# A change to a kernel

A Trainium2 kernel in Tile for eight cores. Each change is traced through the code before it is run; then its result is given, and at the end why.

## The inputs

From the reference program:

~~~python
D_MODEL = 1024
BATCH = 1
SEQ = 256
DEPTH = 2
N_MIXERS = 2
N_MEM = 256
HEAD_DIM = 64
MIX_WIDTH = D_MODEL
MEM_HEADS = 4
MEM_WIDTH = MEM_HEADS * HEAD_DIM
TOK_WIDTH = MIX_WIDTH - MEM_WIDTH
DIFF_HEADS = TOK_WIDTH // (2 * HEAD_DIM)
DIFF_V_DIM = 2 * HEAD_DIM
DIFF_WIDTH = DIFF_HEADS * DIFF_V_DIM
QK_A = DIFF_HEADS * 2 * HEAD_DIM
WIN_Q_HEADS = TOK_WIDTH // HEAD_DIM
WIN_GROUP = 3
WIN_KV_HEADS = WIN_Q_HEADS // WIN_GROUP
WIN_Q_WIDTH = WIN_Q_HEADS * HEAD_DIM
WIN_KV_WIDTH = WIN_KV_HEADS * HEAD_DIM
WIN_WIDTH = WIN_Q_WIDTH
WINDOW = 128
BLOCK = 128
D_FF = 2816
A_IN = 2 * QK_A + DIFF_WIDTH + MEM_WIDTH
B_IN = WIN_Q_WIDTH + 2 * WIN_KV_WIDTH + MEM_WIDTH
N_A = (DEPTH + 1) // 2
N_B = DEPTH // 2
DN_ALPHA = (2 * DEPTH) ** 0.25
DN_BETA = (8 * DEPTH) ** -0.25
LN_EPS = 1e-5
NEG = -1e30
kernel_name = 'hybrid_diffattn_swa_gqa_memory_macaron_deepnorm'
~~~

The reference program's inputs, by name, type and shape, before any split over the cores:

~~~text
x: bfloat16 [1, 256, 1024]
mem: bfloat16 [1, 256, 1024]
ffn1_w13: bfloat16 [2, 1024, 5632]
ffn1_w2: bfloat16 [2, 2816, 1024]
ln1_g: bfloat16 [2, 1024]
ln1_b: bfloat16 [2, 1024]
w_mem_kv: bfloat16 [2, 1024, 512]
w_out: bfloat16 [2, 1024, 1024]
ln2_g: bfloat16 [2, 1024]
ln2_b: bfloat16 [2, 1024]
ffn2_w13: bfloat16 [2, 1024, 5632]
ffn2_w2: bfloat16 [2, 2816, 1024]
ln3_g: bfloat16 [2, 1024]
ln3_b: bfloat16 [2, 1024]
a_w_in: bfloat16 [1, 1024, 2560]
a_lambda_q1: bfloat16 [1, 64]
a_lambda_k1: bfloat16 [1, 64]
a_lambda_q2: bfloat16 [1, 64]
a_lambda_k2: bfloat16 [1, 64]
a_subln_g: bfloat16 [1, 128]
b_w_in: bfloat16 [1, 1024, 1536]
b_sink: bfloat16 [1, 12]
~~~

## The kernel

This version passes the check below.

~~~python
import math
import numpy as np
import ml_dtypes
import concourse.bass as bass
from concourse import mybir
ALU = mybir.AluOpType
AF = mybir.ActivationFunctionType
BF = mybir.dt.bfloat16
F32 = mybir.dt.float32
FR = mybir.dt.float32r
HF = mybir.dt.float16
I32 = mybir.dt.int32
PE = mybir.EngineType.PE
D = 1024
FF = 2816
FS = FF // 8
ALPHA = 4.0 ** 0.25
EPS = 1e-5
EPS_LN = EPS / (ALPHA * ALPHA)
RS = (1.87661680, -1.25213725, 0.375520646)
NEG = -1e30
G8 = [list(range(8))]
def input_shard_spec():
    ax = ("core_a", "core_b", "hbm")
    return {"ffn1_w2": (None, ax, None), "ffn2_w2": (None, ax, None), "w_out": (None, ax, None)}
def _slopes(n):
    return 2.0 ** (-8.0 * np.arange(1, n + 1) / n)
def _const_table():
    t = np.zeros((8, 128, 8), np.float32)
    sa, sb = _slopes(6), _slopes(12)
    for c in range(8):
        unit = c < 6
        t[c, :, 0] = 1.0 if unit else 0.0
        t[c, :, 1] = 0.0 if unit else 1.0
        t[c, :, 2] = -8.0 * sa[c] if unit else 0.0
        t[c, :, 3] = -8.0 * sb[2 * c] if unit else 0.0
        t[c, :, 4] = -8.0 * sb[2 * c + 1] if unit else 0.0
        t[c, :, 5] = NEG if unit else 0.0
        t[c, :, 6] = EPS if unit else 1.0
    return t
def kernel(tc, ins, outs):
    nc = tc.nc
    ve, sc, gp, sy = nc.vector, nc.scalar, nc.gpsimd, nc.sync
    last = {}
    class pe:
        @staticmethod
        def matmul(*a, **k):
            last["pe"] = nc.tensor.matmul(*a, **k)
        @staticmethod
        def transpose(*a, **k):
            last["pe"] = nc.tensor.transpose(*a, **k)
    ctab = nc.inline_tensor(_const_table(), name="core_table")
    bd_d = nc.inline_tensor((np.kron(np.eye(16), np.ones((8, 8))) / 1024).astype(ml_dtypes.bfloat16), name="bd_tab")
    qi, ki = np.arange(128)[:, None, None] + 128 * np.arange(2)[None, :, None], np.arange(256)[None, None, :]
    dist_d = nc.inline_tensor(np.abs(qi - ki).astype(ml_dtypes.bfloat16), name="dist_tab")
    ident_d = nc.inline_tensor(np.eye(128).astype(ml_dtypes.bfloat16), name="ident_tab")
    from contextlib import ExitStack
    es = ExitStack()
    with es:
        wp = es.enter_context(tc.sbuf_pool(name="w", bufs=1))
        wk = es.enter_context(tc.sbuf_pool(name="wk", bufs=2))
        pp = es.enter_context(tc.psum_pool(name="pp", bufs=1))
        def T(shape, dt, name):
            return wp.tile(shape, dt, name=name)
        es.enter_context(tc.manual_schedule())
        def dep(ins_, key):
            tc.add_manual_dep(ins_.ins, last[key].ins.name, mybir.DependencyInfo(mybir.DependencyClass.Sync, mybir.DependencyReason.DATA), reason="pace")
        wz = T([128, 128], BF, "wz")
        ve.memset(wz[:], 0.0)
        def PS(shape, dt, tag, bufs):
            return pp.tile(shape, dt, name=tag, tag=tag, bufs=bufs)
        def fill(n):
            ps = PS([128, 128], F32, "m", 1)
            for _ in range(n):
                nc.tensor.matmul(ps[:], wz[:], wz[:], start=True, stop=True)
        x_nat = wp.tile([128, 2, D], BF, name="x_nat", tag="nat", bufs=1)
        ident = T([128, 128], BF, "ident")
        sc.dma_start(out=ident[:], in_=ident_d[:, :])
        sy.dma_start(out=x_nat[:, 0, :], in_=ins["x"][0, 0:128, :])
        sc.dma_start(out=x_nat[:, 1, :], in_=ins["x"][0, 128:256, :])
        fill(22)
        pid = nc.partition_id()
        is_mem = (pid + 2) // 8
        sc.preload_act_table_set("silu_and_others")
        cst = T([128, 8], F32, "cst")
        rows = T([128, 128], BF, "rows")
        lamv = T([128, 4, 64], BF, "lamv")
        sinkt = T([128, 16], BF, "sinkt")
        bdb = T([128, 128], BF, "bdb")
        bd = T([128, 128], FR, "bd")
        w13 = {}
        w2 = {}
        def load_ffn(l, n, ks=((0, 4), (4, 4))):
            src = ins[f"ffn{n}_w13"]
            t = wp.tile([128, 8, 768], BF, name=f"w13_{l}{n}", tag="w13", bufs=3)
            gp.memset(t[:, :, 352:384], 0.0)
            gp.memset(t[:, :, 736:768], 0.0)
            w13[l, n] = t
            u = wp.tile([128, 3, D], BF, name=f"w2_{l}{n}", tag="w2", bufs=3)
            w2[l, n] = u
            for k0, kp in ks:
                for j in range(2):
                    s = src[l, 128 * k0:128 * (k0 + kp), bass.ds(pid * FS + j * FF, FS)]
                    yield sy.dma_start(out=t[:, k0:k0 + kp, 384 * j:384 * j + FS], in_=s.rearrange("(k p) f -> p k f", p=128))
            s = ins[f"ffn{n}_w2"]
            yield sy.dma_start(out=u[:, 0:2, :], in_=s[l, 0:256, :].rearrange("(k p) d -> p k d", p=128))
            yield sy.dma_start(out=u[0:96, 2, :], in_=s[l, 256:352, :])
        def cols(src2d, off, n, out):
            return sy.dma_start(out=out, in_=src2d[:, bass.ds(off, n)].rearrange("(k p) f -> p k f", p=128))
        for _ in load_ffn(0, 1, ((0, 2), (2, 2), (4, 2), (6, 2))):
            pass
        gp.memset(rows[:], 0.0)
        gp.memset(sinkt[:], NEG)
        def load_rows():
            for i, nm in enumerate(["ln1_g", "ln2_g", "ln3_g", "ln1_b", "ln2_b", "ln3_b"]):
                gp.dma_start(out=rows[16 * i:16 * i + 16, :], in_=ins[nm][:, :].rearrange("l (c p) -> (l c) p", p=128))
            gp.dma_start(out=rows[96:97, :], in_=ins["a_subln_g"][:, :])
            gp.dma_start(out=cst[:], in_=ctab[bass.ds(pid, 1), :, :].rearrange("o p f -> (o p) f"))
        def load_small():
            for i, nm in enumerate(["a_lambda_q1", "a_lambda_k1", "a_lambda_q2", "a_lambda_k2"]):
                gp.dma_start(out=lamv[:, i, :], in_=ins[nm][0:1, :].broadcast_to([128, 64]))
            gp.dma_start(out=bdb[:], in_=bd_d[:, :])
            gp.dma_start(out=sinkt[:, 0:12], in_=ins["b_sink"][0:1, :].broadcast_to([128, 12]))
        wb, wob = {}, {}
        def load_mix(l):
            par = pid % 2
            src = ins["a_w_in" if l == 0 else "b_w_in"][0]
            q = wp.tile([128, 8, 128], BF, name=f"wq{l}", tag="wq", bufs=2)
            kv = [wp.tile([128, 8, 128], BF, name=f"w{c}{l}", tag=f"w{c}", bufs=2) for c in "kv"]
            wob[l] = wp.tile([128, D], BF, name=f"wob{l}", tag="wob", bufs=2)
            wb[l] = (q, *kv)
            offs = (pid * 128 + 768, pid * 128 + 1536) if l == 0 else ((pid // 3) * 128 + 768, (pid // 3) * 128 + 1024)
            mem_offs = (par * 128, par * 128 + 256)
            def kv_load(c):
                with tc.If(pid < 6) as br:
                    cols(src, offs[c], 128, kv[c][:])
                with br.Else():
                    cols(ins["w_mem_kv"][l], mem_offs[c], 128, kv[c][:])
            kv_load(0)
            yield None
            qoff = pid * 128 + is_mem * (1536 if l == 0 else 512)
            yield sy.dma_start(out=q[:, 0:2, :], in_=src[0:256, bass.ds(qoff, 128)].rearrange("(k p) f -> p k f", p=128))
            kv_load(1)
            yield None
            yield sy.dma_start(out=q[:, 2:8, :], in_=src[256:1024, bass.ds(qoff, 128)].rearrange("(k p) f -> p k f", p=128))
            yield sy.dma_start(out=wob[l][:], in_=ins["w_out"][l, :, :])
        def conv_mix(l):
            a = [pid % 3 // 2, ((pid + pid // 6) % 3 + 1) // 2]
            q, *kv = wb[l]
            ts = [q]
            for t in kv:
                n = wp.tile([128, 8, 128], BF, name="wx", bufs=2)
                for s in range(2):
                    gp.tensor_copy(n[:, :, 64 * s:64 * s + 64], t[:, :, bass.ds(a[s] * 64, 64)])
                ts.append(n)
            wb[l] = ts
        mem_nat = T([128, 2, D], BF, "mem_nat")
        for h in range(2):
            sy.dma_start(out=mem_nat[:, h, :], in_=ins["mem"][0, 128 * h:128 * h + 128, :])
        def later():
            yield from load_mix(0)
            yield from load_ffn(0, 2)
            yield from load_ffn(1, 1)
            yield from load_mix(1)
            yield from load_ffn(1, 2)
        later_it = later()
        next(later_it)
        def bulk(n):
            for _ in range(n):
                d = next(later_it, 0)
                if d not in (0, None) and "src" in last:
                    dep(d, "src")
        onesb = T([128, 128], BF, "onesb")
        ones128 = T([128, 128], BF, "ones128")
        dist = T([128, 2, 256], BF, "dist")
        biasA = T([128, 2, 256], F32, "biasA")
        biasB = [T([128, 2, 256], F32, f"biasB{s}") for s in range(2)]
        def zero_v(l):
            for b in range(2):
                gp.memset(vm[l, b][:], 0.0)
                gp.tensor_copy(v01[l, b][:], vm[l, b][:])
        def consts2():
            gp.tensor_scalar(biasA[:], dist[:], cst[:, 2:3], None, ALU.mult)
        def consts3():
            maskw = wk.tile([128, 2, 256], F32, name="maskw", tag="Sb", bufs=2)
            ve.tensor_scalar(maskw[:], dist[:], 128.5, cst[:, 5:6], ALU.is_gt, ALU.mult)
            for s in range(2):
                ve.scalar_tensor_tensor(biasB[s][:], dist[:], cst[:, 3 + s:4 + s], maskw[:], ALU.mult, ALU.add)
        xT0 = T([128, 8, 2, 128], BF, "xT0")
        xor_cur = [T([128, 16, 8], BF, f"xo_i{h}") for h in range(2)]
        epsc = T([128, 1], F32, "epsc")
        ve.memset(epsc[:], EPS_LN)
        ve.memset(onesb[:], 1.0 / 1024.0)
        ve.memset(ones128[:], 1.0 / 128.0)
        def x_T(h):
            for j in range(2):
                ps = PS([128, 4, 128], BF, *(("z", 2) if h == 0 else ("y", 2)))
                for k in range(4):
                    pe.transpose(ps[:, k, :], x_nat[:, h, 512 * j + 128 * k:512 * j + 128 * k + 128], ident[:])
                (ve.tensor_copy if j == 0 else sc.copy)(xT0[:, 4 * j:4 * j + 4, h, :], ps[:])
            ve.tensor_copy(xor_cur[h][:].rearrange("p t m -> p m t"), xT0[:, :, h, bass.ds(pid * 16, 16)])
            yield
        gb = T([128, 97], F32, "gb")
        def prep_gb():
            gbps = PS([128, 97], BF, "gu", 3)
            pe.transpose(gbps[:], rows[0:97, :], ident[0:97, 0:97])
            ve.tensor_copy(gb[:], gbps[:])
        def g_of(n, l):
            return gb[:, (n - 1) * 16 + l * 8:(n - 1) * 16 + l * 8 + 8]
        def b_of(n, l):
            return gb[:, 48 + (n - 1) * 16 + l * 8:48 + (n - 1) * 16 + l * 8 + 8]
        gA = T([128, 1], F32, "gA")
        nls = T([128, 1], F32, "nls")
        nsink = T([128, 2], F32, "nsink")
        psink = T([128, 2], F32, "psink")
        memT = T([128, 8, 256], BF, "memT")
        Sb1 = [T([128, 2, 257], F32, f"Sb1{h}") for h in range(2)]
        gx = T([128, 2, 16, 8], BF, "gx")
        GT = T([128, 2, 128], F32, "GT")
        identx = T([128, 129], BF, "identx")
        epsf = T([128, 2], F32, "epsf")
        epsr = T([128, 2], FR, "epsr")
        def prep_last1():
            gp.memset(epsf[:, 0:1], 0.0)
            gp.memset(epsf[:, 1:2], EPS_LN * 128)
            gp.tensor_copy(epsr[:], epsf[:])
            gp.tensor_copy(identx[:, 0:128], ident[:])
            gp.memset(identx[:, 128:129], 1.0)
            gp.tensor_copy(bd[:], bdb[:])
            for j, f in enumerate((g_of, b_of)):
                gp.tensor_copy(gx[:, j], f(3, 1).unsqueeze(1).broadcast_to([128, 16, 8]))
        def prep_last2():
            ps = PS([128, 2, 128], F32, "m", 1)
            for j in range(2):
                pe.matmul(ps[:, j, :], gx[:, j].rearrange("p t m -> p (t m)"), ident[:], start=True, stop=True)
            ve.tensor_copy(GT[:], ps[:])
        def prep_gA():
            gp.tensor_scalar(gA[:], gb[:, 96:97], 1.0 - lam_init, None, ALU.mult)
            gp.tensor_scalar(gA[:], gA[:], cst[:, 0:1], cst[:, 1:2], ALU.mult, ALU.add)
        lp = T([128, 2, 64], F32, "lp")
        lsum = T([128, 2], F32, "lsum")
        lam_init = 0.8 - 0.6 * math.exp(0.0)
        def prep_lam1():
            for i in range(2):
                ve.tensor_tensor(lp[:, i, :], lamv[:, 2 * i, :], lamv[:, 2 * i + 1, :], ALU.mult)
            ve.tensor_reduce(lsum[:], lp[:], mybir.AxisListType.X, ALU.add)
        lexp = T([128, 2], F32, "lex")
        def lex():
            sc.activation(lexp[:], lsum[:], AF.Exp)
        def prep_lam2():
            lamt = T([128, 1], F32, "lamt")
            gp.tensor_tensor(lamt[:], lexp[:, 1:2], lexp[:, 0:1], ALU.subtract)
            gp.tensor_scalar(lamt[:], lamt[:], lam_init, None, ALU.subtract)
            gp.tensor_scalar(nls[:], lamt[:], cst[:, 0:1], cst[:, 1:2], ALU.mult, ALU.add)
        def prep_sink():
            ve.tensor_copy(psink[:], sinkt[:, bass.ds(pid * 2, 2)])
            ve.tensor_scalar(nsink[:], psink[:], -1.0, None, ALU.mult)
            for h in range(2):
                ve.tensor_copy(Sb1[h][:, :, 256], nsink[:])
        def prep_mem():
            for h in range(2):
                ps = PS([128, 8, 128], BF, "y", 2)
                for k in range(8):
                    pe.transpose(ps[:, k, :], mem_nat[:, h, 128 * k:128 * k + 128], ident[:])
                ve.tensor_copy(memT[:, :, 128 * h:128 * h + 128], ps[:])
                yield
        km, vm, v01 = {}, {}, {}
        for l in range(2):
            for b in range(2):
                vm[l, b] = T([128, 2, 128], F32, f"vm{l}{b}")
                v01[l, b] = T([128, 2, 128], HF, f"v01_{l}{b}")
        def mem_kv(l):
            ps = PS([128, 256], F32, "gu", 3)
            for k in range(8):
                pe.matmul(ps[:], wb[l][1][:, k, :], memT[:, k, :], start=k == 0, stop=k == 7)
            yield
            km[l] = T([128, 256], F32, f"km{l}")
            sc.activation(km[l][:], ps[:], AF.Copy, scale=cst[:, 1:2])
            for b in range(2):
                ps = PS([128, 128], F32, "gu", 3)
                for k in range(8):
                    pe.matmul(ps[:], memT[:, k, 128 * b:128 * b + 128], wb[l][2][:, k, :], start=k == 0, stop=k == 7)
                t = vm[l, b]
                sc.activation(t[:, 0, 0:64], ps[:, 0:64], AF.Copy, scale=cst[:, 1:2])
                sc.activation(t[:, 1, 64:128], ps[:, 64:128], AF.Copy, scale=cst[:, 1:2])
                yield
        NST = 6
        rz, xg = {}, {}
        for i in range(3):
            for h in range(2):
                rz[i, h] = rz[i + 3, h] = T([128, 8, 16, 8], BF, f"rz{i}{h}")
                xg[i, h] = xg[i + 3, h] = T([128, 8, 16, 8], HF, f"xg{i}{h}")
        ofin = [T([128, 128], BF, f"ofin{h}") for h in range(2)]
        og = [T([128, D], BF, f"og{h}") for h in range(2)]
        shared = [t[:] for t in (*[rz[i, h] for i in range(3) for h in range(2)], *[xg[i, h] for i in range(3) for h in range(2)], *og)]
        cc = es.enter_context(tc.collective(replica_groups=G8, shared_outs=shared, sems=24))
        sem_next = iter(range(24))
        load_rows()
        load_small()
        gp.dma_start(out=dist[:], in_=dist_d[:, :, :])
        def a2a(dst, src, n):
            s = cc.sems[next(sem_next)]
            inc = cc.remote_dma_broadcast_einops(dst[:].rearrange("p r t m -> p r (t m)"), src[:].rearrange("p r t m -> p r (t m)"), remote_sem=s, rearrange="R p S f -> S p R f")
            cc.wait_inc(s, inc, acquire=[dst[:]])
            bulk(n)
        def ag(dst, src, n):
            s = cc.sems[next(sem_next)]
            inc = cc.remote_dma_broadcast_einops(dst[:].rearrange("p r t m -> p r (t m)"), src[:].rearrange("p t m -> p (t m)"), remote_sem=s, repeat="R p f -> S p R f")
            cc.wait_inc(s, inc, acquire=[dst[:]])
            bulk(n)
        def xmov(i):
            return lambda h, k: xg[i, h][:].rearrange("p r t m -> p (r t) m")[:, :, k]
        def evac_y(i, h, ps2, scale, act_only):
            stg = wk.tile([128, 8, 16, 8], BF, name="stg")
            for j in range(2):
                dst = stg[:].rearrange("p r t m -> p m (r t)")[:, 4 * j:4 * j + 4, :]
                if j == 1 or (h == 1 and act_only and i == 2):
                    last["src"] = sc.activation(dst, ps2[j][:], AF.Copy, scale=scale)
                else:
                    ve.tensor_scalar(dst, ps2[j][:], scale, None, ALU.mult)
            a2a(rz[i, h], stg, loads_after[i, h, 0])
        def ffn_first():
            W, U = w13[0, 1], w2[0, 1]
            hT = [wk.tile([128, 3, 128], BF, name="hT") for h in range(2)]
            gus = [[PS([128, 2, 128], F32, *t) for t in tags] for tags in ([("gu", 3)] * 3, [("z", 2), ("z", 2), ("m", 1)])]
            def w13_part(h, k0):
                for k in range(k0, k0 + 2):
                    for f in range(3):
                        for j in range(2):
                            pe.matmul(gus[h][f][:, j, :], W[:, k, 384 * j + 128 * f:384 * j + 128 * f + 128], xT0[:, k, h, :], start=k == 0 and j == 0, stop=k == 7 and j == 1)
            def elems(h):
                for f in range(3):
                    e = wk.tile([128, 128], F32, name="e", bufs=6)
                    g, u = gus[h][f][:, 0, :], gus[h][f][:, 1, :]
                    sc.activation(e[:], g, AF.Silu)
                    ve.tensor_tensor(hT[h][:, f, :], e[:], u, ALU.mult)
            w13_part(0, 0)
            yield
            for h, k0 in ((1, 0), (0, 2), (1, 2), (0, 4), (0, 6)):
                w13_part(h, k0)
            elems(0)
            w13_part(1, 4)
            w13_part(1, 6)
            elems(1)
            sc.preload_act_table_set("natural_log_exp_and_others")
            yield
            for h in range(2):
                ys = [PS([128, 4, 128], F32, *(("y", 2) if h == 0 else ("gu", 3))) for _ in range(2)]
                for f in range(3):
                    r = 128 if f < 2 else 96
                    for m in range(8):
                        pe.matmul(ys[m // 4][:, m % 4, :], U[0:r, f, 128 * m:128 * m + 128], hT[h][0:r, f, :], start=f == 0 and m % 4 == 0, stop=f == 2 and m % 4 == 3)
                evac_y(0, h, ys, 0.5 / ALPHA, True)
                yield
        def ffn(i, l, n, h, hold=None, held=(2,)):
            mov = xmov(i - 1)
            W, U = w13[l, n], w2[l, n]
            hT = wk.tile([128, 3, 128], BF, name="hT")
            gus = [PS([128, 2, 128], F32, "gu", 3) for f in range(3)]
            def elem(f, hold=None):
                e = wk.tile([128, 128], F32, name="e", bufs=6)
                g, u = gus[f][:, 0, :], gus[f][:, 1, :]
                sc.activation(e[:], g, AF.Silu)
                ops = [
                    lambda: ve.tensor_tensor(hT[:, f, :], e[:], u, ALU.mult),
                ]
                if hold is None:
                    for o in ops:
                        o()
                else:
                    hold.extend(ops)
            if True:
                for f in range(3):
                    for j in range(2):
                        for k in range(8):
                            pe.matmul(gus[f][:, j, :], W[:, k, 384 * j + 128 * f:384 * j + 128 * f + 128], mov(h, k), start=k == 0, stop=k == 7)
                        if j == 0:
                            yield
                    elem(f, hold if f in held else None)
                    yield
                if hold is not None and hold:
                    for o in hold:
                        o()
                    hold.clear()
            ys = [PS([128, 4, 128], F32, "y", 2) for _ in range(2)]
            for f in range(3):
                r = 128 if f < 2 else 96
                for m in range(8):
                    pe.matmul(ys[m // 4][:, m % 4, :], U[0:r, f, 128 * m:128 * m + 128], hT[0:r, f, :], start=f == 0 and m % 4 == 0, stop=f == 2 and m % 4 == 3)
                if f == 1:
                    yield
            evac_y(i, h, ys, 0.5 / ALPHA, True)
            yield
        def ln(i, l, n, h, hold=None, on_act=True, first=0, fine=False):
            def slot(k):
                if hold and k >= first:
                    hold.pop(0)()
            zs = PS([128, 160], F32, "z", 2)
            z = zs[:, 0:128]
            z3 = z.rearrange("p (t m) -> p t m", m=8)
            st = zs[:, 128:160]
            for s in range(8):
                pe.matmul(z, ident[:], rz[i, h][:, s, :, :].rearrange("p t m -> p (t m)"), start=s == 0, stop=False)
            pe.matmul(z, ident[:], xor_cur[h][:].rearrange("p t m -> p (t m)"), start=False, stop=True)
            zz = wk.tile([128, 2, 16, 8], BF, name="zz")
            sc.activation(zz[:, 1], z3, AF.Square)
            sc.copy(zz[:, 0], z3)
            yield
            for m in range(8):
                pe.matmul(st, onesb[:], zz[:, :, :, m], start=m == 0, stop=m == 7)
            y2 = wk.tile([128, 16], F32, name="y2")
            sc.activation(y2[:], st[:, 0:16], AF.Square)
            yield
            mv = wk.tile([128, 16], F32, name="mv")
            ve.tensor_copy(mv[:], st[:, 0:16])
            if fine:
                yield
            mean = mv[:]
            rstd = wk.tile([128, 16], F32, name="rstd")
            var = wk.tile([128, 16], F32, name="var")
            c = wk.tile([128, 16, 8], F32, name="cz")
            bc = lambda t: t.unsqueeze(2).broadcast_to([128, 16, 8])
            if on_act:
                ve.tensor_tensor(var[:], st[:, 16:32], y2[:], ALU.subtract)
            else:
                ve.scalar_tensor_tensor(var[:], st[:, 16:32], EPS_LN, y2[:], ALU.add, ALU.subtract)
            gg = g_of(n, l).unsqueeze(1).broadcast_to([128, 16, 8])
            bb = b_of(n, l).unsqueeze(1).broadcast_to([128, 16, 8])
            if on_act:
                sc.activation(rstd[:], var[:], AF.Ln, bias=epsc[:, 0:1])
                sc.activation(rstd[:], rstd[:], AF.Exp, scale=-0.5)
                if fine:
                    yield
                ve.tensor_tensor(c[:], z3, bc(mean), ALU.subtract)
                if fine:
                    yield
                ve.tensor_tensor(c[:], c[:], gg, ALU.mult)
                if fine:
                    yield
                ve.tensor_tensor(c[:], c[:], bc(rstd[:]), ALU.mult)
                if fine:
                    yield
            else:
                ve.tensor_tensor(c[:], z3, bc(mean), ALU.subtract)
                gp.tensor_tensor(c[:], c[:], gg, ALU.mult)
                ve.tensor_scalar(rstd[:].bitcast(I32), var[:].bitcast(I32), -0.5, float(0x5F3759DF), ALU.mult, ALU.add)
                slot(0)
                ve.tensor_tensor(y2[:], rstd[:], var[:], ALU.mult)
                slot(1)
                ve.tensor_tensor(y2[:], y2[:], rstd[:], ALU.mult)
                q2 = wk.tile([128, 16], F32, name="q2")
                ve.scalar_tensor_tensor(q2[:], y2[:], RS[1] / RS[2], y2[:], ALU.add, ALU.mult)
                ve.scalar_tensor_tensor(c[:], c[:], RS[2], bc(rstd[:]), ALU.mult, ALU.mult)
                slot(2)
                ve.scalar_tensor_tensor(c[:], bc(q2[:]), RS[0] / RS[2], c[:], ALU.add, ALU.mult)
                slot(3)
            xb = T([128, 16, 8], HF, f"xb{i}{h}")
            xsrc = ve.tensor_tensor(xb[:], c[:], bb, ALU.add)
            xor_cur[h] = xb
            while hold:
                hold.pop(0)()
            yield
            last["src"] = xsrc
            if i < NST - 1:
                ag(xg[i, h], xb, loads_after[i, h, 1])
            yield
        qT = {l: T([128, 256], HF, f"qT{l}") for l in range(2)}
        kT = {l: T([128, 256], HF, f"kT{l}") for l in range(2)}
        def proj(i, l, h):
            mov = xmov(i - 1)
            hs = slice(128 * h, 128 * h + 128)
            for j, dst in ((1, kT[l]), (0, qT[l])):
                ps = PS([128, 128], F32, "gu", 3)
                for k in range(8):
                    pe.matmul(ps[:], wb[l][j][:, k, :], mov(h, k), start=k == 0, stop=k == 7)
                if j == 0:
                    sc.copy(dst[:, hs], ps[:])
                else:
                    ve.scalar_tensor_tensor(dst[:, hs], ps[:], cst[:, 0:1], km[l][:, hs], ALU.mult, ALU.add)
                yield
            ps = PS([128, 128], F32, "gu", 3)
            for k in range(8):
                pe.matmul(ps[:], mov(h, k), wb[l][2][:, k, :], start=k == 0, stop=k == 7)
            yield
            v = v01[l, h]
            if l == 0:
                ve.scalar_tensor_tensor(v[:], ps[:].unsqueeze(1).broadcast_to([128, 2, 128]), cst[:, 0:1], vm[l, h][:], ALU.mult, ALU.add)
            else:
                for s in range(2):
                    cs = slice(64 * s, 64 * s + 64)
                    ve.scalar_tensor_tensor(v[:, s, cs], ps[:, cs], cst[:, 0:1], vm[l, h][:, s, cs], ALU.mult, ALU.add)
            yield
        def attn(i, l, h):
            hs = slice(128 * h, 128 * h + 128)
            nm = wk.tile([128, 2], F32, name="nm")
            sm = wk.tile([128, 2], F32, name="sm")
            P = wk.tile([128, 2, 260], HF, name="P")
            Sb = Sb1[h] if l == 1 else wk.tile([128, 2, 256], F32, name="Sb", tag="Sb", bufs=2)
            nk = 257 if l == 1 else 256
            S = [PS([128, 256], F32, *(("gu", 3) if h == 0 else ("z", 2))) for s in range(2)]
            for s in range(2):
                ss = slice(64 * s, 64 * s + 64)
                pe.matmul(S[s][:], qT[l][ss, hs], kT[l][ss, :], start=True, stop=True)
            for s in range(2):
                bias = biasA[:, h, :] if l == 0 else biasB[s][:, h, :]
                init = 3e38 if l == 0 else nsink[:, s:s + 1]
                ve.tensor_tensor_reduce(Sb[:, s, 0:256], S[s][:], bias, -0.125, init, ALU.add, ALU.min, nm[:, s:s + 1])
                sc.activation(P[:, s, 0:nk], Sb[:, s, :], AF.Exp, bias=nm[:, s:s + 1], scale=-1.0, accum_out=sm[:, s:s + 1])
            yield
            rc = wk.tile([128, 2], F32, name="rc")
            ve.reciprocal(rc[:], sm[:])
            dg = wk.tile([128, 2, 128], HF, name="dg")
            for s in range(2):
                if l == 0 and s == 1:
                    ve.tensor_scalar(dg[:, s, :], ident[:], rc[:, s:s + 1], nls[:, 0:1], ALU.mult, ALU.mult)
                else:
                    ve.tensor_scalar(dg[:, s, :], ident[:], rc[:, s:s + 1], None, ALU.mult)
            yield
            PTs = wk.tile([128, 2, 2, 128], HF, name="PTs")
            for s in range(2):
                PT = PS([128, 2, 128], F32, *(("y", 2) if h == 0 else ("gu", 3)))
                for kb in range(2):
                    pe.matmul(PT[:, kb, :], P[:, s, 128 * kb:128 * kb + 128], dg[:, s, :], start=True, stop=True)
                (ve.tensor_copy if s == 1 and h == 1 else sc.copy)(PTs[:, s], PT[:])
            yield
            oT = PS([128, 128], F32, "z", 2)
            for s in range(2):
                for kb in range(2):
                    pe.matmul(oT[:], v01[l, kb][:, s, :], PTs[:, s, kb, :], start=s + kb == 0, stop=s + kb == 2)
            of = wk.tile([128, 128], HF, name="of")
            if l == 0:
                sq = wk.tile([128, 128], BF, name="sq")
                sc.activation(sq[:], oT[:], AF.Square)
                ve.tensor_scalar(of[:], oT[:], gA[:, 0:1], None, ALU.mult)
                yield
                ms = PS([128, 128], F32, *(("gu", 3) if h == 0 else ("z", 2)))
                pe.matmul(ms[:], ones128[:], sq[:], start=True, stop=True)
                rr = wk.tile([128, 128], HF, name="rr")
                rl = wk.tile([128, 128], F32, name="rl")
                sc.activation(rl[:], ms[:], AF.Ln, scale=cst[:, 0:1], bias=cst[:, 6:7])
                sc.activation(rr[:], rl[:], AF.Exp, scale=-0.5)
                yield
            else:
                (sc.copy if h == 0 else ve.tensor_copy)(of[:], oT[:])
                yield
                yield
            ys = [PS([128, 4, 128], F32, *(("y", 2) if h == 0 else ("gu", 3))) for _ in range(2)]
            for m in range(8):
                pe.matmul(ys[m // 4][:, m % 4, :], wob[l][:, 128 * m:128 * m + 128], of[:], start=True, stop=True)
            yield
            if l == 0:
                stg = wk.tile([128, 8, 16, 8], BF, name="stg")
                rb = rr[:].unsqueeze(1).broadcast_to([128, 4, 128])
                y1 = wk.tile([128, 4, 128], HF, name="y1")
                dst = stg[:].rearrange("p r t m -> p m (r t)")
                sc.activation(y1[:], ys[1][:], AF.Copy, scale=1.0 / ALPHA)
                ve.scalar_tensor_tensor(dst[:, 0:4, :], ys[0][:], 1.0 / ALPHA, rb, ALU.mult, ALU.mult)
                last["src"] = ve.tensor_tensor(dst[:, 4:8, :], y1[:], rb, ALU.mult)
                a2a(rz[i, h], stg, loads_after[i, h, 0])
            else:
                evac_y(i, h, ys, 1.0 / ALPHA, False)
            yield
        def ln_last(i, h):
            zs = PS([128, 132], F32, "z", 2)
            z, z1 = zs[:, 0:128], zs[:, 0:129]
            for s in range(8):
                pe.matmul(z1, rz[i, h][:, s, :, :].rearrange("p t m -> p (t m)"), identx[:], start=s == 0, stop=False)
            pe.matmul(z1, xor_cur[h][:].rearrange("p t m -> p (t m)"), identx[:], start=False, stop=True)
            sq = wk.tile([128, 128], F32, name="lsq")
            ss = wk.tile([128, 2], FR, name="lss")
            with nc.allow_low_precision(reason="the sum is rounded once, to fp32r, for the matmul"):
                sc.activation(sq[:], z, AF.Square, accum_out=ss[:, 1:2])
            sc.copy(ss[:, 0:1], zs[:, 128:129])
            yield
            st = PS([128, 2], F32, "gu", 3)
            pe.matmul(st[:], bd[:], epsr[:], start=True, stop=False)
            pe.matmul(st[:], bd[:], ss[:], start=False, stop=True)
            yield
            mean = wk.tile([128, 1], F32, name="lmean")
            nv = wk.tile([128, 1], F32, name="lnv")
            rstd = wk.tile([128, 1], F32, name="lrstd")
            c = wk.tile([128, 128], F32, name="lc")
            ve.tensor_scalar(nv[:], st[:, 0:1], st[:, 0:1], -1.0, ALU.mult, ALU.mult)
            ve.tensor_copy(mean[:], st[:, 0:1])
            sc.activation(rstd[:], st[:, 1:2], AF.Ln, bias=nv[:, 0:1])
            sc.activation(rstd[:], rstd[:], AF.Exp, scale=-0.5)
            ve.scalar_tensor_tensor(c[:], z, mean[:, 0:1], GT[:, 0], ALU.subtract, ALU.mult)
            last["fin"] = ve.scalar_tensor_tensor(ofin[h][:], c[:], rstd[:, 0:1], GT[:, 1], ALU.mult, ALU.add)
            s = cc.sems[next(sem_next)]
            inc = cc.remote_dma_broadcast_einops(og[h][:], ofin[h][:], remote_sem=s, repeat="R (t m) p -> S (R t) (m p)", sizes={"t": 16, "m": 8})
            cc.wait_inc(s, inc, acquire=[og[h][:]])
            yield
            od = sy.dma_start(out=outs[0][0, 128 * h:128 * h + 128, :], in_=og[h][:])
            if h == 0:
                dep(od, "fin")
            yield
        def go(g, n=99):
            for _ in range(n):
                if next(g, 0) == 0:
                    break
        la_n = [[0, 0, 3, 8], [0, 0, 0, 3], [3, 0, 0, 4], [1, 0, 0, 5], [0] * 4, [0] * 4]
        loads_after = {(i, h, x): la_n[i][2 * h + x] for i in range(6) for h in range(2) for x in range(2)}
        go(x_T(0))
        go(x_T(1))
        fill(2)
        hold = []
        fb = ffn_first()
        go(fb)
        pm = prep_mem()
        zero_v(0)
        for l in range(2):
            i = 3 * l
            la = ln(i, l, 1, 0, fine=l == 0)
            lb = ln(i, l, 1, 1, fine=l == 0)
            mk = mem_kv(l)
            if l == 0:
                pass
            else:
                conv_mix(1)
                go(fb, 6)
                sc.preload_act_table_set("natural_log_exp_and_others")
            go(fb)
            if l == 0:
                go(pm, 1)
                prep_gb()
                go(la, 1)
                go(pm)
                go(la, 1)
                go(lb, 1)
                go(la, 4)
                go(lb, 1)
                go(mk, 1)
                go(lb, 2)
                go(la, 1)
                go(lb, 1)
                go(la, 1)
                go(lb, 1)
                go(la)
                consts2()
                go(lb, 2)
                prep_lam1()
                go(mk, 1)
                lex()
                go(mk)
            else:
                go(la, 1)
                go(mk, 1)
                go(la, 2)
                go(lb, 1)
                go(la)
                go(lb, 2)
                go(mk)
            go(mk)
            go(lb)
            if l == 0:
                prep_lam2()
                prep_gA()
                prep_last1()
                zero_v(1)
            pa, pb = proj(i + 1, l, 0), proj(i + 1, l, 1)
            aa, ab = attn(i + 1, l, 0), attn(i + 1, l, 1)
            if l == 0:
                go(pa, 2)
                go(pb, 2)
                go(aa, 1)
            else:
                go(pa)
                fill(4)
                go(pb, 2)
                go(aa, 1)
            go(ab, 1)
            go(pa, 1)
            go(pb, 1)
            fill(16 if l else 8)
            go(aa, 1)
            go(pa, 1)
            go(pb, 1)
            go(aa, 1)
            fill(6)
            go(ab, 1)
            go(aa, 1)
            go(ab, 1)
            if l == 0:
                go(aa, 3)
                fill(4)
                go(ab, 1)
                go(ab, 2)
                fill(6)
                go(ab)
            else:
                go(aa)
                go(ab, 1)
                fill(4)
                go(ab)
            if l == 0:
                prep_sink()
            else:
                fill(4)
            la, lb = ln(i + 1, l, 2, 0), ln(i + 1, l, 2, 1)
            hold = []
            fa, fb = ffn(i + 2, l, 2, 0), ffn(i + 2, l, 2, 1, hold=hold if l == 0 else None)
            go(la, 1)
            fill(8)
            go(la)
            fill(8)
            go(lb, 1)
            fill(8)
            go(lb)
            sc.preload_act_table_set("silu_and_others")
            fill(14)
            go(fa)
            if l == 0:
                consts3()
                prep_last2()
            la = ln(i + 2, l, 3, 0, hold, False)
            if l == 0:
                go(fb, 4)
                go(la, 1)
                go(fb, 1)
                go(la, 1)
                go(fb, 1)
                go(la, 1)
                go(fb, 1)
                go(la)
                go(fb)
            else:
                la = ln_last(i + 2, 0)
                go(fb, 6)
                sc.preload_act_table_set("natural_log_exp_and_others")
                go(fb)
                go(la, 1)
            fill(16 if l == 0 else 6)
            if l == 0:
                ha, hold = [], []
                lb = ln(i + 2, l, 3, 1, ha, False, 2)
                fa, fb = ffn(i + 3, 1, 1, 0, hold=ha, held=(0, 1)), ffn(i + 3, 1, 1, 1)
                go(fa, 1)
                go(lb, 1)
                go(fa, 1)
                go(lb, 1)
                go(fa, 2)
                go(lb)
                go(fa)
            else:
                lb = ln_last(i + 2, 1)
                go(la, 2)
                go(lb, 3)
                go(la)
                go(lb)
~~~

## The check

Each version is built for the chip and then run in the instruction-level simulator with its race detector on. The run must end, and the outputs must be finite and agree with the reference within bounds. A version can fail by a data race, a semaphore race, a deadlock, NaN or inf, wrong values, a read of memory that it has not written, or a refusal by the build. The simulator fills memory that was never written with NaN and refuses most reads of bytes that still belong to an earlier tile. Tile gives a tile its slot at its first write; tiles of one tag take their slots in the order in which the code first writes them, while other ready work may be reordered; a deadlock over slots is found when the kernel is built. The race detector takes semaphore waits and drains, with what follows from them, as order. Queue order serves between TensorE's matmuls and transposes, except in the row-tile case below; on another engine it does not order a compute instruction's write after an earlier compute instruction's read, whatever the distance. It also counts as data races, when nothing orders them, two engines on one PSUM bank and 32-partition quadrant, reads included; two matmuls from different row tiles of one tiling mode into one bank and quadrant; and two Pool instructions in which different Q7 cores both read or both write the same 16 partitions, the cores being counted from each operand's start partition. A wait on an engine's compute instruction covers its earlier compute instructions. Most reads of SBUF or PSUM bytes last written under another tensor's name are refused, padding included.

## Change 1, to the kernel above

~~~diff
--- before.py
+++ after.py
@@ -442,17 +442,11 @@
                     yield
             else:
                 ve.tensor_tensor(c[:], z3, bc(mean), ALU.subtract)
-                gp.tensor_tensor(c[:], c[:], gg, ALU.mult)
-                ve.tensor_scalar(rstd[:].bitcast(I32), var[:].bitcast(I32), -0.5, float(0x5F3759DF), ALU.mult, ALU.add)
+                gp.tensor_scalar(rstd[:], var[:], -0.5, None, ALU.pow)
                 slot(0)
-                ve.tensor_tensor(y2[:], rstd[:], var[:], ALU.mult)
-                slot(1)
-                ve.tensor_tensor(y2[:], y2[:], rstd[:], ALU.mult)
-                q2 = wk.tile([128, 16], F32, name="q2")
-                ve.scalar_tensor_tensor(q2[:], y2[:], RS[1] / RS[2], y2[:], ALU.add, ALU.mult)
-                ve.scalar_tensor_tensor(c[:], c[:], RS[2], bc(rstd[:]), ALU.mult, ALU.mult)
+                ve.tensor_tensor(c[:], c[:], gg, ALU.mult)
                 slot(2)
-                ve.scalar_tensor_tensor(c[:], bc(q2[:]), RS[0] / RS[2], c[:], ALU.add, ALU.mult)
+                ve.tensor_tensor(c[:], c[:], bc(rstd[:]), ALU.mult)
                 slot(3)
             xb = T([128, 16, 8], HF, f"xb{i}{h}")
             xsrc = ve.tensor_tensor(xb[:], c[:], bb, ALU.add)
~~~

### Trace

1. The diff has one hunk, in the `else` branch (`on_act=False`) of `ln`.
   - Removed: the Pool multiply of `c` by `gg`, the VectorE bit-trick seed of `rstd`, two `y2` products, tile `q2`, two `scalar_tensor_tensor` on `c`, and `slot(1)`.
   - Added: `gp.tensor_scalar(rstd[:], var[:], -0.5, None, ALU.pow)`, `ve.tensor_tensor(c, c, gg, mult)`, `ve.tensor_tensor(c, c, bc(rstd), mult)`.
   - Buffers: `rstd`, `var`, `c` (SBUF, F32, tags of their names, bufs 2). No PSUM bank, semaphore index or matmul changes.

2. Who runs the branch? `la = ln(i + 2, l, 3, 0, hold, False)` and `lb = ln(i + 2, l, 3, 1, ha, False, 2)`. With l=1, `la` is replaced by `ln_last` before any step, so only i=2, h=0 and h=1 with l=0 run it: two executions.

3. Values. `var` is `(st[:,16:32] + EPS_LN) - y2`, with `y2` the square of the mean: variance plus epsilon, from `scalar_tensor_tensor(var, st, EPS_LN, y2, ALU.add, ALU.subtract)`. The old chain gave an approximation of var^-0.5: seed r, t = r·r·var, then r·RS[2]·(t² + RS[1]/RS[2]·t + RS[0]/RS[2]). At t=1 this is 1.8766 − 1.2521 + 0.3755 = 1.0000. So the old `c` was (z−mean)·g·rstd. The new one is (z−mean)·g·var^-0.5, the same quantity, exact to rounding. Can var be zero or negative, giving NaN under pow? The activations are of order one after normalisation, and bf16 rounding of `zz` is far below variance near 1. This closes: the old bit trick needed positive var too.

4. Is `pow` legal on Pool with an immediate? Operands are SBUF only: `var` is a `wk` tile, `rstd` a `wk` tile, both F32 [128,16]. PSUM is not touched, so the GpSimd restriction is met. The passing code has Pool `tensor_scalar` with `ALU.mult`, `ALU.subtract` and None as second scalar, so the form is accepted. Whether `ALU.pow` is taken on Pool the Trainium skill does not say; Pool runs software on Q7 cores, and a power in software is plausible. A residual risk of refusal stays.

5. First write and slots. `rstd`, `var`, `c` are still requested in the same order. First writes: `var` on VectorE, `c` on VectorE, `rstd` now on Pool. Each tag has its own rotation of 2, and `rstd` instances are still first written in call order: la then lb. `q2` was used only here; its tag vanishes, freeing space. `y2` is first written by ScalarE, read by the `var` line, and no longer rewritten, so its later release is only earlier.

6. Could the slot hold deadlock? The third `rstd` waits for the first's readers, the last of which is `ve.tensor_tensor(c, c, bc(rstd))`, issued earlier in trace. No cycle: Pool waits on VectorE's `var`, VectorE's third op waits on Pool's `rstd`, and the order of issue follows the trace.

7. Do the slots matter? For `la`, `hold` is the list bound before the branch. In l=0 `fb` is built with that same `hold`, `held=(2,)`: one op appended at f=2. For `fb` `go(fb,4)` reaches f=1's second yield, `go(fb,1)` runs f=2 j=0, the next `go(fb,1)` runs f=2 j=1 and `elem(2, hold)`, appending the multiply. `la` has three `go(la,1)`... and `go(la)` continues.
   Sequence: fb 4, la to yield 1, fb 5, la to yield 2, fb 6 (append), la to yield 3 (`fine` false; this segment holds mv, the branch and xb). `slot(0)` with first=0 pops the one op; `slot(2)`, `slot(3)` find it empty. Then fb continues with `hold` empty and goes on to `ys`. hT f=2 is written before it is read.

8. For `lb`, `ha`, first=2, `held=(0,1)`. `go(fa,1)` runs f=0 j=0; `go(lb,1)`; `go(fa,1)` runs f=0 j=1 and appends; `go(lb,1)`; `go(fa,2)` runs all of f=1, appending a second; `go(lb)` meets `slot(0)` (k<2, skipped), `slot(2)` pops one, `slot(3)` pops the second. `while hold` drains any rest. Dropping `slot(1)` loses nothing: it was skipped here and empty in step 7.

9. Races. `rstd` Pool write to VectorE read, and `var` VectorE write to Pool read, are cross-engine pairs that Tile tracks. Does the Pool write split cores? Partitions 0–127 in and out, core k on 16k..16k+15, so neighbours share no partitions across cores. The multiply by `gg` leaves Pool, removing a handoff of `c`. In this branch `z3` in PSUM is still read only by the first subtraction; `gg` slices `gb` on VectorE, and its multiply has no PSUM input.

10. `xsrc` is still the add, and `last["src"]` points to it, so pacing holds. Weighing: the riskiest new access is the Pool `pow` on `var`, closed by `var` being written in SBUF by the preceding VectorE line. What stays open is only whether the builder and simulator take `ALU.pow` there. The forecast is a pass.

Verdict before the run: it passes the check (chance of passing: 85 in 100).

### Result

The version was refused by the build.

~~~text
AssertionError: tensor_scalar on nc.gpsimd: op0=pow and op1=bypass must each be one of bypass, add, subtract, mult, max, min, is_equal, is_gt, is_ge, is_le, is_lt, the Pool engine's TENSOR_SCALAR op set (neuron-cc: NCC_IXCG966 "Instruction engine check failed (Pool)"; a bit-vector op pair is a Vector-engine-only form there, NCC_IBIR766). not_equal and the bit-vector ops run on nc.vector.tensor_scalar; divide, pow, mod and abs_max on neither engine's tensor_scalar
~~~

## Trying a fix

The message refuses op0=pow with op1=bypass on nc.gpsimd. Only one printed call matches: change 1's `gp.tensor_scalar(rstd[:], var[:], -0.5, None, ALU.pow)`, where None becomes bypass. Step 4 left this question open. The listed Pool set holds add, subtract, mult, max, min and comparisons; pow is on neither engine's tensor_scalar, so moving the call to VectorE would be refused too. A repair can supply var^-0.5 from accepted operations before `c` is multiplied by `bc(rstd[:])`. The former seed and the polynomial in t = r·r·var do so: RS sums to about 1.0000 at t = 1. Completing `rstd` itself, with the polynomial on Pool, keeps the change's two plain VectorE multiplies of `c`. Ln and Exp on ScalarE would instead call for another activation table between Silu calls.

~~~diff
--- before.py
+++ after.py
@@ -443,5 +443,12 @@
             else:
                 ve.tensor_tensor(c[:], z3, bc(mean), ALU.subtract)
-                gp.tensor_scalar(rstd[:], var[:], -0.5, None, ALU.pow)
+                ve.tensor_scalar(rstd[:].bitcast(I32), var[:].bitcast(I32), -0.5, float(0x5F3759DF), ALU.mult, ALU.add)
+                gp.tensor_tensor(y2[:], rstd[:], var[:], ALU.mult)
+                gp.tensor_tensor(y2[:], y2[:], rstd[:], ALU.mult)
+                q2 = wk.tile([128, 16], F32, name="q2")
+                gp.tensor_scalar(q2[:], y2[:], RS[2], RS[1], ALU.mult, ALU.add)
+                gp.tensor_tensor(q2[:], q2[:], y2[:], ALU.mult)
+                gp.tensor_scalar(q2[:], q2[:], RS[0], None, ALU.add)
+                gp.tensor_tensor(rstd[:], rstd[:], q2[:], ALU.mult)
                 slot(0)
                 ve.tensor_tensor(c[:], c[:], gg, ALU.mult)
~~~

Every Pool operation is now mult or add on SBUF operands that start at partition 0, so each Q7 core keeps its own partitions. The seed stays in the VectorE form that passed, and the result matches the old approximation to rounding. `q2` returns with two buffers for two executions, the space of the passing kernel. The remaining risk is the longer Pool chain and its handoffs of `rstd`, `var` and `y2`, which Tile tracks as dependencies. Chance of passing: 91 in 100.

The patched version passed the check.

The run confirms that the build takes the patched lines and that the values stay within bounds; the patched version was not run on a chip. The patch cures the fault. It keeps the `gg` multiply and the last multiply of `c` on VectorE, but gives up the single power instruction: the seed and the polynomial return, the latter as six Pool instructions. No other printed line needs mending.

## Why change 1 failed

The rule that decides the case comes from the message: an ALU op is accepted or refused for one instruction on one engine, and the assertion fires while the kernel is being built, before any simulation. What protected these lines before the change is that the branch had no power at all. It built the inverse square root from `ALU.mult` and `ALU.add`, and its only Pool instruction there was a multiply.

On a chip. The build refuses this version, so no program exists and nothing reaches a chip.

The trace in hindsight. Step 4 reached the deciding question and then leaned on "a power in software is plausible". It took the acceptance of the form with `ALU.mult` and `ALU.subtract` as support for the form with another op. The printed code offered a warning, not a proof: every `gp.tensor_scalar` of the passing kernel uses only mult, add or subtract, and the removed lines spent six VectorE instructions on the inverse square root and its product with `c`, without `pow`. Step 10 named this as the open point and still forecast a pass.

Steps 7 and 8, on the held ops and the dropped `slot(1)`, hold, and the patched version, which keeps those slots, passed.

To carry over. When a change gives an instruction an ALU op that no such instruction on the same engine in the passing kernel uses, check that op against that engine's list for that very instruction; that the form is accepted with `mult` or `subtract` shows nothing about `pow`.
